# A change to a kernel

A Trainium2 kernel in Tile. Each change is traced through the code before it is run; then its result is given, and at the end why.

## The inputs

From the reference program:

~~~python
D_MODEL = 1024
BATCH = 1
SEQ = 1024
DEPTH = 1
CHUNK = 64
N_LEFT_CHUNKS = 8
HEAD_DIM = 64
N_HEADS_A = 8
N_HEADS_B = 8
WIDTH_A = N_HEADS_A * HEAD_DIM
WIDTH_B = N_HEADS_B * HEAD_DIM
MIX_WIDTH = WIDTH_A + WIDTH_B
MAX_REL = 128
Q_BLOCK = 128
D_FF = 2816
CONV_WIDTH = 3
EPS = 1e-6
NEG_INF = -1e30
kernel_name = "hybrid_chunked_stickbreaking_convffn"
_drawn_inputs = setup_inputs
def setup_inputs(seed: int = 0) -> dict:
    key = jax.random.key(seed)
    ks = jax.random.split(key, 16)
    f32 = jnp.float32
    x = jax.random.normal(ks[0], (BATCH, SEQ, D_MODEL), f32)
    norm1_g = 1.0 + 0.02 * jax.random.normal(ks[1], (DEPTH, D_MODEL), f32)
    w_in = jax.random.normal(ks[2], (DEPTH, D_MODEL, 3 * MIX_WIDTH), f32) * D_MODEL ** -0.5
    rel_bias = 0.1 * jax.random.normal(ks[3], (DEPTH, N_HEADS_A, 2 * MAX_REL + 1), f32)
    norm_a_g = 1.0 + 0.02 * jax.random.normal(ks[4], (DEPTH, WIDTH_A), f32)
    norm_b_g = 1.0 + 0.02 * jax.random.normal(ks[5], (DEPTH, WIDTH_B), f32)
    w_out = jax.random.normal(ks[6], (DEPTH, MIX_WIDTH, D_MODEL), f32) * MIX_WIDTH ** -0.5
    norm2_g = 1.0 + 0.02 * jax.random.normal(ks[7], (DEPTH, D_MODEL), f32)
    w_ffn_in = jax.random.normal(ks[8], (DEPTH, D_MODEL, 2 * D_FF), f32) * D_MODEL ** -0.5
    conv_w = jax.random.normal(ks[9], (DEPTH, CONV_WIDTH, 2 * D_FF), f32) * CONV_WIDTH ** -0.5
    conv_b = 0.01 * jax.random.normal(ks[10], (DEPTH, 2 * D_FF), f32)
    w_ffn_out = jax.random.normal(ks[11], (DEPTH, D_FF, D_MODEL), f32) * D_FF ** -0.5
    final_g = 1.0 + 0.02 * jax.random.normal(ks[12], (D_MODEL,), f32)
    return {"x": x, "norm1_g": norm1_g, "w_in": w_in, "rel_bias": rel_bias,
            "norm_a_g": norm_a_g, "norm_b_g": norm_b_g, "w_out": w_out,
            "norm2_g": norm2_g, "w_ffn_in": w_ffn_in, "conv_w": conv_w,
            "conv_b": conv_b, "w_ffn_out": w_ffn_out, "final_g": final_g}
def setup_inputs(seed=0):
    import zlib
    import numpy as np
    out = dict(_drawn_inputs(seed))
    spreads = {}
    factors = {'norm_a_g': 5.319, 'norm_b_g': 5.129, 'norm2_g': 5.023, 'conv_b': 8.0, 'final_g': 2.887}
    for name, (base, spread) in spreads.items():
        noise = np.random.default_rng([zlib.crc32(name.encode()), seed]).standard_normal(out[name].shape)
        drawn = base * np.exp(spread * noise) if base else spread * noise
        out[name] = __import__('jax').numpy.asarray(drawn.astype(out[name].dtype))
    for name, factor in factors.items():
        out[name] = (out[name] * factor).astype(out[name].dtype)
    return out
~~~

## The kernel

This version passes the check below. Parts that the changes do not touch are left out, as marked.

~~~python
from contextlib import ExitStack, contextmanager
import concourse.bass as bass
import concourse.tile as tile
from concourse import mybir
from concourse._compat import with_exitstack
from concourse.masks import make_identity
F32 = mybir.dt.float32
F32R = mybir.dt.float32r
BF16 = mybir.dt.bfloat16
AF = mybir.ActivationFunctionType
ALU = mybir.AluOpType
AX = mybir.AxisListType
P = 128
T = 1024
D = 1024
KT = 8
G = 2
GW = 512
FF = 2816
NF = FF // P
EPS = 1e-6
# ... lines 22 to 28 stand in the diff
POOLD = (2, 6)
POOLM = (2,)
RATE_B, LEAD_B = 32.0, 8.0
RATES_A, LEAD_A = (27.0, 27.0, 27.5, 28.5), 4.0
DRAIN = 1.6
PAUSE = 0.66
LATE = 3
SQ_LAG = 2
WARM = 10
TAIL_A = (6, 8, 4)
X2_TAGS = ("x0", "x1", "x2", "x3", "x4", "x5", "h0", "l0")
H2_TAGS = {0: ("x6", "x7")}
C_G1, C_G2, C_GY, C_GF, C_W0, C_W1, C_W2, C_CB, C_TB = 0, 8, 16, 24, 32, 76, 120, 164, 208
# ... lines 42 to 45 left out
def tile_hybrid_block(
# ... lines 47 to 54 left out
    w_up: bass.AP,
    w_dn: bass.AP,
    outT: bass.AP,
):
    nc = tc.nc
    V, S, PE, GP = nc.vector, nc.scalar, nc.tensor, nc.gpsimd
    cp = ctx.enter_context(tc.tile_pool(name="cp", bufs=1))
    wp = ctx.enter_context(tc.tile_pool(name="wp", bufs=2))
    ps = ctx.enter_context(tc.tile_pool(name="ps", bufs=2, space=bass.MemoryType.PSUM))
    dp = ctx.enter_context(tc.tile_pool(name="dp", bufs=1, space=bass.MemoryType.DRAM))
    pools = {}
    @contextmanager
    def stage(name):
        with tc.tile_pool(
            name=f"{name}p", bufs=2, space=bass.MemoryType.PSUM, reuse_waits="tile"
        ) as pools["psum"]:
            with tc.tile_pool(name=f"{name}s", bufs=2, reuse_waits="tile") as pools["sbuf"]:
                yield
    def big(name):
        return pools["psum"].tile([P, 2 * GW], F32, tag="big", name=name)
    def zbank(name):
        return pools["psum"].tile([P, GW], F32, tag="z", name=name, bufs=4)
    def med(name):
        return ps.tile([P, GW], F32, tag="med", name=name)
    def pj(name):
        return ps.tile([P, GW], F32, tag="pj", name=name)
# ... lines 81 to 84 left out
    def c1(off):
        return cst[:, off : off + 1]
# ... lines 87 to 119 left out
    def sub(out, a, b, eng=None):
        (eng or V).tensor_tensor(out=out, in0=a, in1=r32(b), op=ALU.subtract)
    def split(hi, lo, src, eng=None):
        S.copy(hi, src)
        sub(lo, src, hi, eng)
    def weights(src, name, pool=wp, tags=("wh", "wl"), eng=None, raw=None, lo_eng=None, bufs=None):
        if raw is None:
            raw = wp.tile([P, D], F32, tag="wr", name=f"{name}_r", bufs=1)
        if src is not None:
            (eng or nc.sync).dma_start(raw, src)
        hi = pool.tile([P, D], F32R, tag=tags[0], name=f"{name}_h", bufs=bufs)
        lo = pool.tile([P, D], F32R, tag=tags[1], name=f"{name}_l", bufs=bufs)
        split(hi, lo, raw, lo_eng)
        return hi, lo
    def rows(g):
        return slice(g * GW, (g + 1) * GW)
    def mm3(outs, wh, wl, sl, mh, ml, first, last, groups=(0, 1)):
        for i, (w, t) in enumerate(((wh, mh), (wh, ml), (wl, mh))):
            for o, g in zip(outs, groups):
                PE.matmul(
                    o, w[:, sl], t[:, rows(g)],
                    start=first and i == 0, stop=last and i == 2,
                )
    def cols(k):
        return slice(k * P, (k + 1) * P)
    def root(r, sums, width):
        S.activation(r, sums, AF.Sqrt, bias=eps, scale=1.0 / width)
        V.reciprocal(r, r)
    def totals(sums, nc_, name):
        o = med(f"{name}_ms")
        for n, s in enumerate(sums):
            for c in range(nc_):
                PE.matmul(
                    o[:, 2 * c : 2 * c + 2], s[:, cols(c)], ones[:, :2],
# ... lines 154 to 156 left out
    def rstd(sums, c0, c1, width, rn, name):
        root(rn[:, c0:c1], totals(sums, c1 - c0, name), width)
    def across(ob, rn, c0, c1):
        for c in range(c0, c1):
            PE.transpose(ob[:, cols(c - c0)], rn[:, c : c + 1].to_broadcast([P, P]), ident)
    def spread(rn, c0, c1, rb, name):
        ob = med(f"{name}_rb")[:, : (c1 - c0) * P]
        across(ob, rn, c0, c1)
        S.copy(rb, ob)
# ... lines 166 to 168 left out
    rn1 = one("rn1", "rn1", shape=(P, 8))
    rn2 = one("rn2", "rn2", shape=(P, 8))
    rn3 = one("rn3", "rn3", shape=(P, 8))
    with tc.tile_pool(name="kp", bufs=2) as kp:
        rb1 = kp.tile([P, T], F32, tag="rb", name="rb1", bufs=1)
        def work(tag, name, dt=F32):
            return pools["sbuf"].tile([P, 2 * GW], dt, tag=tag, name=name)
        def half_work(tag, name, dt=F32, bufs=4):
            return pools["sbuf"].tile([P, GW], dt, tag=tag, name=name, bufs=bufs)
        def slot(k, name, dt=F32):
            return one(f"x{k}", name, dt, pool=cp if k < 8 else kp) if k < 8 else kp.tile(
                [P, T], dt, tag=f"x{k}", name=name, bufs=1
            )
        pe_order = tc.manual_schedule(engines={PE.engine})
        pe_order.__enter__()
        start = stage("start")
        start.__enter__()
        zero = kp.tile([P, 2 * GW], BF16, tag="tmp", name="zero")
        V.memset(zero, 0.0)
        warm = pj("warm")
        for _ in range(WARM):
            PE.matmul(warm, zero[:, :P], zero[:, :GW], start=True, stop=True)
        def preload(src, name, tag, pool=wp, tags=("wh", "wl"), bufs=None):
            return weights(src, name, pool, tags, raw=work(tag, f"{name}_r"), bufs=bufs)
        halves = (slice(0, GW), slice(GW, T))
        raw = work("wa", "q0_r")
        pre = {12: (wp.tile([P, D], F32R, tag="wh", name="q0_h"), wp.tile([P, D], F32R, tag="wl", name="q0_l"))}
        t0 = slot(0, "xin0")
        nc.sync.dma_start(raw[:, halves[0]], w_in[12][:, halves[0]])
        nc.sync.dma_start(t0[:, halves[0]], xT[0][:, halves[0]])
# ... lines 199 to 237 left out
        V.tensor_tensor(out=sums[0], in0=sums[0], in1=sums[1], op=ALU.add)
        pre[0] = preload(w_v[0], "v0_0", "wa", kp, ("y1", "y2"), 1)
        pre[1] = preload(w_v[1], "v0_1", "wb", kp, ("x10", "x11"), 1)
        def project(ct, outs, name):
            wh, wl = weights(w_in[ct], name, lo_eng=GP)
# ... lines 243 to 287 left out
        def project_qk(n):
            base, p = (12, n) if n < 4 else (0, n - 4)
            for ct, what, stack in ((base + p, "q", stack_q), (base + 4 + p, "k", stack_k)):
                outs = [pj(f"{what}{n}_p{g}") for g in range(G)]
                wh, wl = weights(w_in[ct], f"{what}{n}", lo_eng=GP)
# ... lines 293 to 297 left out
                for i, (g, k) in enumerate(steps):
# ... lines 299 to 301 left out
                    last = count[g] == KT
# ... lines 303 to 307 left out
        def project_v(n):
# ... lines 309 to 312 left out
            for half_t in range(2):
                os = [pj(f"v{n}_p{half_t}_{i}") for i in range(2)]
# ... lines 315 to 335 left out
        class BlockB:
# ... lines 337 to 342 left out
            def scores(self):
                qa, qb, ka, kb, la, lb = qk_of[self.n]
                d, c0, w, nm = self.d, self.c0, self.w, self.nm
# ... lines 346 to 373 left out
            def suffix(self):
                j, nm, c0, w = self.j, self.nm, self.c0, self.w
# ... lines 376 to 394 left out
                    self.e = kp.tile([P, GW], F32, tag="eb", name=f"e{nm}")
                    S.activation(self.e[:, :w], tt[:, c0:], AF.Exp, scale=-1.0)
            def output(self):
                j, nm, c0, w = self.j, self.nm, self.c0, self.w
# ... lines 399 to 414 left out
            bias = kp.tile([P, 2, 2 * P], F32, tag="eb", name=f"bias{p}")
# ... lines 416 to 423 left out
        class BlockA:
# ... lines 425 to 430 left out
            def scores(self, h):
# ... lines 432 to 434 left out
                bias, qs, nm = bias_of[p], cols(i), f"a{p}_{i}_{h}"
# ... lines 436 to 457 left out
                pr = pools["sbuf"].tile([P, 5 * P], F32, tag="ws", name=f"p{nm}", bufs=3)
# ... lines 459 to 468 left out
            def turn(self, h):
                nk, nm = self.nk, f"a{self.p}_{self.i}"
                m = min(nk, 4)
                if h == 0:
                    self.pt = pools["sbuf"].tile([P, 10, P], F32, tag="pt", name=f"pt{nm}")
# ... lines 474 to 511 left out
        x2, yh, yl, yb_of, yq_of, bias_of = {}, {}, {}, {}, {}, {}
# ... lines 513 to 545 left out
        def out_b(dps, before_g1=()):
            for dp in dps:
                wh, wl = weights(w_out[dp], f"wob{dp}")
# ... lines 549 to 573 left out
        tc.keep_in_program_order(S.preload_act_table_set("natural_log_exp_and_others"))
        for st, o in ((stack_q, oq), (stack_k, ok)):
            for _ in st(0, [o[:, rows(g)] for g in range(G)]):
                pass
            next(v0)
        start.__exit__(None, None, None)
        at = {"qk": -1, "av": -1}
        def filler():
            yield from v0
            for n in range(1, 8):
                if n % 2 == 0:
                    while at["av"] < n - 3:
                        yield None
                    yield from project_v(n)
                while at["qk"] < n - 2:
                    yield None
                yield from project_qk(n)
            while at["qk"] < 6:
                yield None
            yield from out_b(range(LATE), prepare_b(rbb_of[0], 1))
            while at["qk"] < 7:
                yield None
            yield from out_b(range(LATE, 4))
        fill = filler()
        done = [0.0]
        def run(amount):
            done[0] -= amount
            while done[0] < 0:
                c = next(fill, None)
                if c is None:
# ... lines 604 to 606 left out
        def need(n):
            def missing():
                return len(qk_of.get(n, ())) < 6 or n not in v_of
            while missing():
                c = next(fill)
                if c is not None:
# ... lines 613 to 616 left out
        x2_d = [dp.tile([P, T], F32, tag=f"x2{d}", name=f"x2d{d}") for d in range(KT)]
        with stage("b"):
            blocks = [
                BlockB(n, g, j) for n in range(4) for g in range(G) for j in range(4 * g + 4)
            ]
            run(LEAD_B)
            for b in range(len(blocks) + 2):
                cur = blocks[b] if b < len(blocks) else None
                step = (cur.cost * RATE_B if cur else DRAIN) / 3
                if cur:
                    if cur.g == 0 and cur.j == 0:
                        need(cur.n)
                        yb_of[cur.n] = kp.tile([P, T], F32, tag=f"y{(0, 1, 2, 1)[cur.n]}", name=f"y{cur.n}", bufs=1)
                        at["qk"] = cur.n - 1
                    cur.scores()
                    if b == len(blocks) - 1:
                        at["qk"] = 3
# ... lines 634 to 637 left out
                if 0 <= b - 2 < len(blocks):
                    o = blocks[b - 2]
                    o.output()
                    if o.g == 1 and o.j == 7:
                        n, y = o.n, yb_of[o.n]
                        at["av"] = n
                        nc.sync.dma_start(spill[n], y)
                        for g in range(G):
                            S.activation(y[:, rows(g)], y[:, rows(g)], AF.Square)
# ... lines 647 to 650 left out
        a_stage.__enter__()
        blocks = [BlockA(p, i) for p in range(4) for i in range(KT)]
# ... lines 653 to 657 left out
        for b in range(len(blocks) + 2):
# ... lines 659 to 662 left out
            if b == len(blocks):
                at["qk"] = 7
            if cur and cur.i == 0:
                n, p = cur.n, cur.p
                at["qk"] = n - 1
                need(n)
            if b in (2, 3):
                g = b - 2
                V.tensor_copy(
                    rn2[:, 4 * g : 4 * g + 4], totals([yb_of[0][:, rows(g)]], 4, f"nb_{g}")
# ... lines 673 to 680 left out
            if cur and cur.p == 3 and cur.i in (3, 4):
                g = cur.i - 3
                V.tensor_copy(
                    rn3[:, 4 * g : 4 * g + 4], totals([sq_of[0][:, rows(g)]], 4, f"na_{g}")
# ... lines 685 to 687 left out
            for h in range(2):
# ... lines 689 to 691 left out
                if ending and h == 0:
                    ending.output()
                    if ending.i == 7:
                        at["av"] = ending.n
                    if ending.i % 4 == 3:
                        p, r = ending.p, rows(ending.i // 4)
                        yq = yq_of[p]
                        if p == 0:
                            if ending.i == 3:
                                sq_of[0] = kp.tile([P, T], F32, tag="y3", name="sq_a", bufs=1)
                            S.activation(sq_of[0][:, r], yq, AF.Square)
                        else:
                            S.activation(yq, yq, AF.Square)
# ... lines 705 to 711 left out
        for _ in range(TAIL_A[0]):
            next(fill, None)
        add_last(1)
        root(rn3, rn3, 512)
        rba = kp.tile([P, T], F32, tag="rb", name="rba", bufs=1)
        for _ in range(TAIL_A[1]):
            next(fill, None)
        for g in range(G):
            for _ in range(TAIL_A[2]):
                next(fill, None)
            spread(rn3, 4 * g, 4 * g + 4, rba[:, rows(g)], f"na_{g}")
        for _ in fill:
            pass
        def norm_part(d, r, accs, pool, name):
            x2_part(x2, d, r, accs, pool, name)
        def x2_part(x2, d, r, accs, pool, name, sq=None):
            own = KT - len(accs)
            if d == 0 or d > own:
                S.activation(accs[max(d - own, 0)], x2[d][:, r], AF.Square)
            else:
                if sq is None:
                    sq = pool.tile([P, GW], F32, tag="sq", name=f"{name}_sq{d}", bufs=1)
                sq = sq[:, : r.stop - r.start]
                S.activation(sq, x2[d][:, r], AF.Square)
                GP.tensor_tensor(out=accs[0], in0=accs[0], in1=sq, op=ALU.add)
        wa = [
            weights(w_out[4 + dp], f"woa{dp}", pool, (hi, lo), bufs=bufs)
            for dp, (pool, hi, lo, bufs) in enumerate((
                (wp, "wh", "wl", None), (wp, "wh", "wl", None),
                (kp, "x8", "x9", 1), (kp, "x10", "x11", 1),
            ))
        ]
# ... lines 744 to 770 stand in the diff
                nc.sync.dma_start(x2_d[d][:, rows(g)], x2[d][:, rows(g)])
# ... lines 772 to 781 stand in the diff
        lo, hi = halves
        def at(slot, name, dt=F32):
            pool = wp if slot == "wr" else fp if slot[0] == "s" else cp
            return pool.tile([P, T], dt, tag=slot, name=name, bufs=1)
        def minus(out, a, b, eng):
# ... lines 787 to 793 stand in the diff
        def conv(ct, o, t):
            S.activation(t, o, AF.Identity, bias=c1(C_CB + ct), scale=c1(C_W2 + ct))
            for lag, c in ((1, C_W1), (2, C_W0)):
                V.scalar_tensor_tensor(
                    out=t[:, lag:], in0=o[:, : T - lag], scalar=c1(c + ct),
                    in1=t[:, lag:], op0=ALU.mult, op1=ALU.add,
                )
        act_d = [dp.tile([P, T], F32, tag=f"a{f}", name=f"act{f}") for f in range(NF)]
        t3, tb, up_p, up_raw = [None] * 4, [None] * 4, {}, {}
        scratch = [at(f"s{12 + i}", f"scr{i}") for i in range(2)]
        RAWS = (("wr", "x3"), ("s4", "s5"))
        def load_up(f):
            up_raw[f] = [at(t, f"up{ct}_r") for t, ct in zip(RAWS[f % 2], (f, NF + f))]
            for t, ct in zip(up_raw[f], (f, NF + f)):
                nc.sync.dma_start(t, w_up[ct])
        def prepare_up(f):
            g, v = up_raw.pop(f)
            wh, wl = [wp.tile([P, D], F32R, tag=t, name=f"up{f}{t}") for t in ("wh", "wl")]
            split(wh, wl, g, V)
# ... lines 813 to 841 stand in the diff
            pair, r = {
                "b11": (hp2[k], lo), "t1": (hp2[k], hi), "b21": (hp2[k + 4], lo),
                "b22": (hp2[k + 4], hi), "t4": (tb[k], lo), "t2": (tb[k], hi),
            }[what]
            return pair[0][:, r], pair[1][:, r]
        def product(o, f, left, what, start=True):
            wh, wl = up_p[f].pop(left)
            for k in range(4):
                bh, bl = right(what, k)
                for i, (w, t) in enumerate(((wh, bh), (wh, bl), (wl, bh))):
                    PE.matmul(
                        o, w[:, cols(k)], t, start=start and k == 0 and i == 0,
                        stop=k == 3 and i == 2, skip_group_check=True,
                    )
        def finish(f, cg, cv):
            gt, vt = at("s9", f"gt{f}"), at(("s10", "l0")[f % 2], f"vt{f}")
            conv(f, cg, gt)
            conv(NF + f, cv, vt)
# ... lines 860 to 918 stand in the diff
            cg, cv = at("s7", f"cg{f}"), at("s8", f"cv{f}")
            r = halves[f % 2]
            u2, u3 = scratch[0][:, r], scratch[1][:, r]
            a, e = zbank(f"u{f}_a"), zbank(f"u{f}_e")
            p1 = fp.tile([P, GW], F32, tag="eb", name=f"p1_{f}", bufs=1)
            product(a, f, "a11", "b11")
            S.copy(p1, a)
            after(0)
            b = med(f"u{f}_b")
# ... lines 928 to 942 stand in the diff
            plus(cv[:, lo], u3, d, V)
            after(5)
            product(e, f, "s4", "b22", False)
            plus(cg[:, hi], u2, e, V)
            finish(f, cg, cv)
            after(6)
        dn_raw, where, n_piece, halves_of = {}, {}, [0], {}
        def load_down(p, what, slot):
            f = 2 * p + what // 2
            t = at(slot, f"dr{p}_{what}")
            nc.sync.dma_start(t, act_d[f] if what % 2 else w_dn[f])
            dn_raw[p, what], where[p, what] = t, slot
        def cut(src, name, eng):
            n = n_piece[0] % (RING + 4)
            n_piece[0] += 1
            if n < RING:
                return piece(src, name, eng)
            if (n - RING) % 2 == 0:
                halves_of[0] = [wp.tile([P, D], F32R, tag=t, name=f"{name}{t}") for t in ("wh", "wl")]
            h, l = [t[:, halves[(n - RING) % 2]] for t in halves_of[0]]
            split(h, l, src, eng)
            return h, l
        def prepare_down(entry):
            i, p = entry
            w0, x0 = dn_raw[p, 0], dn_raw[p, 1]
            w1, x1 = (dn_raw[p, 2], dn_raw[p, 3]) if i else (None, None)
            a, b, nm = None, None, f"{p}_{i}"
            if i == 0:
# ... lines 971 to 987 stand in the diff
                minus(b, b, x0[:, lo], V)
            else:
                a, b = w1[:, hi], x1[:, lo]
# ... lines 991 to 997 stand in the diff
            n = len(bank)
# ... lines 999 to 1015 stand in the diff
        def step_down(n=1):
            for _ in range(n):
                if "now" not in steps:
                    e = next(ready, None)
                    if e is None:
                        return
                    steps["now"], steps["entry"] = prepare_down(e), e
                    steps["half"] = 0
                next(steps["now"])
                steps["half"] += 1
# ... lines 1026 to 1031 stand in the diff
            if p < 5:
                free = {5: (1, 0), 6: (3, 2)}.get(i, ())
                if i == 6 and p:
                    return
                for n in free:
                    if waiting:
                        load_down(*waiting.pop(0), where[p, n])
# ... lines 1039 to 1045 stand in the diff
            for n, f in enumerate((2 * NP, 2 * NP + 1)):
                last_raw[f] = [at(where[1 + n, k], f"lr{f}_{k}") for k in (2, 3)]
# ... lines 1048 to 1054 stand in the diff
            ]
            res = [
                at(where[7, i], f"res{i}").rearrange("p (d t) -> p d t", d=4) for i in range(2)
            ]
            sqs = [at(where[8, i], f"n3_sq{i}") for i in range(2)]
            def final(c0, c_end):
                sl = slice(c0 * P, c_end * P)
                rstd([a[:, sl] for a in accs], c0, c_end, D, rn2, f"n3_{c0}")
                yield
                n = (c_end - c0) * P
                ob = zbank(f"n3_{c0}_rb")[:, :n]
                across(ob, rn2, c0, c_end)
                rb = fp.tile([P, GW], F32, tag="eb", name=f"n3_{c0}_rbs", bufs=1)[:, :n]
                S.copy(rb, ob)
                pool_d = POOLD if c_end == KT else POOLM
                for d in sorted(range(KT), key=lambda d: d not in pool_d):
                    x = x2[d][:, sl]
                    y = res[d // 4][:, d % 4, :] if c_end == KT else x
                    if d in pool_d:
                        GP.tensor_tensor(out=y, in0=x, in1=rb, op=ALU.mult)
                    else:
                        V.scalar_tensor_tensor(
                            out=y, in0=x, scalar=c1(C_GF + d), in1=ob, op0=ALU.mult, op1=ALU.mult
                        )
                    if c_end < KT:
                        nc.sync.dma_start(outT[d][:, sl], y)
                    if d not in pool_d:
                        yield
            def go(steps):
                for _ in range(steps):
                    while todo and next(todo[0], 1):
                        todo.pop(0)
            todo = []
            for c0, c_end in LAST:
                sl = slice(c0 * P, c_end * P)
                for d in range(KT):
                    o = (med if d % 2 else pj)(f"dnl_{d}_{c0}")[:, : (c_end - c0) * P]
                    for n, f in enumerate(chunk):
                        (wh, wl), (xh, xl) = last_w[f], last_x[f]
                        for i, (w, t) in enumerate(((wh, xh), (wh, xl), (wl, xh))):
                            PE.matmul(
                                o, w[:, cols(d)], t[:, sl], start=n == 0 and i == 0,
                                stop=n == len(chunk) - 1 and i == 2,
                            )
                    V.tensor_tensor(out=x2[d][:, sl], in0=x2[d][:, sl], in1=o, op=ALU.add)
                    x2_part(x2, d, sl, [a[:, sl] for a in accs], None, f"n3_{c0}", sqs[d % 2][:, :GW])
                    if d in (POOLD if c_end == KT else POOLM):
                        S.activation(x2[d][:, sl], x2[d][:, sl], AF.Copy, scale=c1(C_GF + d))
                    if d > 0:
                        go(2 if d == KT - 1 else 1)
                todo.append(final(c0, c_end))
# ... lines 1106 to 1115 stand in the diff
                nxt = prepare_up(f + 1)
                def after(n, nxt=nxt):
                    if n in (0, 1, 3, 4):
                        next(nxt)
            else:
                for n, slot in enumerate(("wr", "x3", "s4", "s5")):
                    load_down(0, n, slot)
                def after(n):
                    if n == 0:
                        step_down(2)
                    if n == 3:
                        for p, slots in ((1, ("s0", "s3")), (2, ("s11", "s6"))):
                            for k in range(2):
                                load_down(p, k, slots[k])
                    if n == 4:
                        for p, slots in ((3, ("x6", "x7")), (4, ("h1", "l1"))):
                            for k in range(2):
                                load_down(p, k, slots[k])
                        for p, slot in zip(range(1, 5), ("h2", "l2", "h3", "l3")):
                            load_down(p, 2, slot)
                        step_down(2)
                    if n == 5:
                        for p, slot in zip(range(1, 5), ("s1", "s2", "x0", "x4")):
                            load_down(p, 3, slot)
                        step_down(2)
            up_pair(f, after)
        u2n += [at(f"s{12 + i}", f"u2_{i}") for i in range(2)]
        for d, slot in enumerate(("h4", "l4", "h5", "l5", "h6", "l6", "h7", "l7")):
            x2n[d] = at(slot, f"x2n{d}")
# ... lines 1145 to 1150 stand in the diff
                if i == 2:
                    bank[c, i] = bank[c, 0]
                elif i in (3, 6):
                    bank[c, i] = bank[c, i - 2]
                else:
                    bank[c, i] = banks((i in (0, 2, 4)) == (c == 0))
                if (c, i) == (0, 2):
                    waiting += [(q, k) for q in range(5, 10) for k in (0, 1)]
                    for pair in early:
                        for slot in pair:
                            load_down(*waiting.pop(0), slot)
                    waiting += [(q, 2) for q in range(5, 10)] + [(q, 3) for q in range(5, 10)]
                if (c, i) == (1, 0):
                    load_last()
            o = bank[c, i]
            (xh, xl), (wh, wl) = dn_p.pop((i, p))
            for m in range(4):
                for j, (w, t) in enumerate(((wh, xh), (wh, xl), (wl, xh))):
                    PE.matmul(
                        o[m], w[:, cols(m)], t,
# ... lines 1171 to 1184 stand in the diff
def _layout(inputs):
    import numpy as np
    def a(name):
        return np.asarray(inputs[name])
    def cols(v):
        return v.reshape(-1, P).T
    def tiles(w):
        k, n = w.shape
        return w.reshape(k // P, P, n // P, P).transpose(2, 1, 0, 3).reshape(n // P, P, k)
    w_in = a("w_in")[0]
    w_v = np.concatenate([w_in[:, 2560:3072], w_in[:, 1024:1536]], axis=1)
    w_out = a("w_out")[0].reshape(2, 4, P, 4, 2 * P)[::-1].transpose(0, 3, 2, 1, 4).reshape(8, P, D)
    w_v = w_v.reshape(2, 4, P, 4, 2 * P).transpose(3, 0, 2, 1, 4).reshape(8, P, D)
# ... lines 1198 to 1200 left out
    consts = np.concatenate(
        [
            cols(a("norm1_g")[0]), cols(a("norm2_g")[0]), cols(a("norm_a_g")[0]),
            cols(a("norm_b_g")[0]), cols(a("final_g")), cols(conv_w[0]), cols(conv_w[1]),
            cols(conv_w[2]), cols(a("conv_b")[0]), np.broadcast_to(rel[:, -1], (P, 8)),
# ... lines 1206 to 1208 left out
    return {
        "xT": a("x")[0].T.reshape(KT, P, T),
# ... lines 1211 to 1215 left out
        "w_up": tiles(a("w_ffn_in")[0]),
        "w_dn": a("w_ffn_out")[0].reshape(NF, P, D),
    }
def kernel(**inputs):
# ... lines 1220 to 1224 left out
    for name, v in _layout(inputs).items():
        v = _np.ascontiguousarray(v)
        arrays[f"in_{name}_dram"] = v
        args.append(
            nc.dram_tensor(f"in_{name}_dram", v.shape, mybir.dt.from_np(v.dtype), kind="ExternalInput").ap()
        )
    out = nc.dram_tensor("out_0_dram", (KT, P, T), F32, kind="ExternalOutput").ap()
# ... lines 1232 to 1234 left out
    return _np.ascontiguousarray(r.results[0]["out_0_dram"].reshape(D, T).T)[None]
~~~

## The check

Each version is built for the chip and then run in the instruction-level simulator with its race detector on. The run must end, and the outputs must be finite and agree with the reference within bounds. A version can fail by a data race, a semaphore race, a deadlock, NaN or inf, wrong values, a read of memory that it has not written, or a refusal by the build. The simulator fills memory that was never written with NaN and refuses most reads of bytes that still belong to an earlier tile. Tile gives a tile its slot at its first write; tiles of one tag take their slots in the order in which the code first writes them, while other ready work may be reordered; a deadlock over slots is found when the kernel is built. The race detector takes semaphore waits and drains, with what follows from them, as order. Queue order serves between TensorE's matmuls and transposes, except in the row-tile case below; on another engine it does not order a compute instruction's write after an earlier compute instruction's read, whatever the distance. It also counts as data races, when nothing orders them, two engines on one PSUM bank and 32-partition quadrant, reads included; two matmuls from different row tiles of one tiling mode into one bank and quadrant; and two Pool instructions in which different Q7 cores both read or both write the same 16 partitions, the cores being counted from each operand's start partition. A wait on an engine's compute instruction covers its earlier compute instructions. Most reads of SBUF or PSUM bytes last written under another tensor's name are refused, padding included.

## Change 1, to the kernel above

~~~diff
--- before.py
+++ after.py
@@ -22,7 +22,8 @@
 NEG = -1e30
 EMAX = float(2.0 ** 60)
 K_ORDER = (tuple(range(8)), (0, 4, 1, 5, 2, 6, 3, 7))
-RING, AHEAD = 7, 4
+RING = 7
+POOL_I = (0, 3, 6)
 T_SLOTS = (("s0", "s1", "s2"), ("s3", "x0", "x4"), ("s11", "x1", "x5"), ("s6", "x2", "h0"))
 CHUNKS = (range(5), range(5, 10))
 LAST = ((0, 3), (3, 6), (6, 8))
@@ -744,27 +745,34 @@
         acc0 = kp.tile([P, 2 * GW], F32, tag="v", name="n2_acc0", bufs=4)
         accs = {0: [acc0[:, rows(i)] for i in range(2)]}
         hp2 = [None] * KT
-        def second_norm(g, pool):
+        def second_norm(g):
             r = rows(g)
-            rb2 = pool().tile([P, GW], F32, tag="eb", name=f"rb2_{g}", bufs=(2, 1)[g])
             rstd(accs[g], 4 * g, 4 * g + 4, D, rn1, f"n2_{g}")
             yield
-            spread(rn1, 4 * g, 4 * g + 4, rb2, f"n2_{g}")
-            for i, k in enumerate(K_ORDER[g]):
+            ob = med(f"n2_{g}_rb")
+            across(ob, rn1, 4 * g, 4 * g + 4)
+            for k in K_ORDER[g]:
                 if g == 0:
                     hp2[k] = hpair(k, "h2", H2_TAGS.get(k))
                 f = x2[k][:, r]
                 V.scalar_tensor_tensor(
-                    out=f, in0=f, scalar=c1(C_G2 + k), in1=rb2, op0=ALU.mult, op1=ALU.mult
+                    out=f, in0=f, scalar=c1(C_G2 + k), in1=ob, op0=ALU.mult, op1=ALU.mult
                 )
-                split(hp2[k][0][:, r], hp2[k][1][:, r], f, GP if g == 0 or i % 2 else V)
+                split(hp2[k][0][:, r], hp2[k][1][:, r], f)
                 yield
-        norms = [second_norm(0, lambda: kp), second_norm(1, lambda: pools["sbuf"])]
+        own_order = tc.manual_schedule(engines={V.engine, S.engine, GP.engine})
+        norms = [second_norm(g) for g in range(G)]
         up_w = {}
+        def first_weights(ct):
+            up_w[ct] = weights(None, f"up{ct}", raw=up_r[ct])
         for g in range(G):
             if g == 1:
                 at1 = wp.tile([P, 2 * GW], F32, tag="wr", name="n2_at1", bufs=1)
                 accs[1] = [at1[:, rows(i)] for i in range(2)]
+                up_r = {ct: kp.tile([P, D], F32, tag="v", name=f"up{ct}_r", bufs=4) for ct in (0, NF)}
+                for ct in (0, NF):
+                    nc.sync.dma_start(up_r[ct], w_up[ct])
+                own_order.__enter__()
             for d in range(KT):
                 for _ in out_part(*wa[d // 2], 0, d, g, "pa"):
                     pass
@@ -772,10 +780,8 @@
                 norm_part(d, rows(g), accs[g], kp, f"n2_{g}")
                 for _ in range((0, (1, 1, 1, 1, 1, 1, 1, 2)[d])[g]):
                     next(norms[0])
-        for ct in (0, NF):
-            raw = kp.tile([P, D], F32, tag="v", name=f"up{ct}_r", bufs=4)
-            up_w[ct] = weights(w_up[ct], f"up{ct}", raw=raw)
-        fh, fl = [a for a, _ in hp2], [b for _, b in hp2]
+                if g == 1 and d in (4, 6):
+                    first_weights((0, NF)[d // 2 - 2])
         a_stage.__exit__(None, None, None)
     with stage("ffn"):
         fp = pools["sbuf"]
@@ -787,7 +793,7 @@
             eng.tensor_tensor(out=out, in0=a, in1=b, op=ALU.subtract)
         def plus(out, a, b, eng):
             eng.tensor_tensor(out=out, in0=a, in1=b, op=ALU.add)
-        def piece(src, name, eng):
+        def piece(src, name, eng=None):
             h, l = [fp.tile([P, GW], F32R, tag=t, name=f"{name}{t}", bufs=RING) for t in ("ph", "pl")]
             split(h, l, src, eng)
             return h, l
@@ -813,29 +819,38 @@
             p = up_p[f] = {"a11": (wh[:, lo], wl[:, lo]), "a12": (wh[:, hi], wl[:, hi])}
             plus(v[:, lo], v[:, lo], v[:, hi], GP)
             minus(g[:, lo], v[:, lo], g[:, lo], GP)
-            p["s2"] = piece(g[:, lo], f"us2_{f}", GP)
+            if f > 2:
+                p["s2"] = piece(g[:, lo], f"us2_{f}", GP)
             minus(g[:, hi], g[:, hi], g[:, lo], V)
+            if f == 2:
+                p["s4"] = piece(g[:, hi], f"us4_{f}")
+                p["s2"] = piece(g[:, lo], f"us2_{f}")
+                yield
             minus(g[:, lo], v[:, hi], g[:, lo], V)
             p["s3"] = piece(g[:, lo], f"us3_{f}", GP)
-            yield
+            if f > 2:
+                yield
             p["s1"] = piece(v[:, lo], f"us1_{f}", GP)
-            yield
+            if f > 2:
+                yield
             p["a22"] = piece(v[:, hi], f"ua22_{f}", GP)
             yield
-            p["s4"] = piece(g[:, hi], f"us4_{f}", GP)
-            yield
+            if f > 2:
+                p["s4"] = piece(g[:, hi], f"us4_{f}", GP)
+                yield
+        def raw_t1(k):
+            return scratch[k // 2][:, halves[k % 2]]
         def combine(k):
-            a, b = x2[k], x2[k + 4]
-            minus(a[:, lo], a[:, hi], a[:, lo], V)
-            minus(a[:, hi], b[:, hi], a[:, hi], GP)
-            minus(b[:, hi], b[:, hi], a[:, lo], V)
+            a, b, t1 = x2[k], x2[k + 4], raw_t1(k)
+            minus(t1, a[:, hi], a[:, lo], V)
+            minus(a[:, hi], b[:, hi], a[:, hi], V)
+            minus(b[:, hi], b[:, hi], t1, V)
             minus(b[:, lo], b[:, lo], b[:, hi], V)
             s0, s1, s2 = T_SLOTS[k]
             t3[k] = at(s0, f"t3_{k}", F32R)
             tb[k] = [at(s, f"tb_{k}_{s}", F32R) for s in (s1, s2)]
-            split(*tb[k], b, V if k % 2 else GP)
-            split(t3[k][:, lo], t3[k][:, hi], a[:, hi], GP)
-            split(hp2[k][0][:, hi], hp2[k][1][:, hi], a[:, lo], V)
+            split(t3[k][:, lo], t3[k][:, hi], a[:, hi])
+            split(*tb[k], b)
         def right(what, k):
             if what == "t3":
                 return t3[k][:, lo], t3[k][:, hi]
@@ -860,59 +875,87 @@
             S.activation(gt, gt, AF.Silu)
             V.tensor_tensor(out=vt, in0=vt, in1=gt, op=ALU.mult)
             nc.sync.dma_start(act_d[f], vt)
-        def up_first(between):
+        def up_first():
             o = {(g, ct): zbank(f"u{ct}_{g}") for g in range(G) for ct in (0, NF)}
-            cg, cv = at("s7", "cg0"), at("s8", "cv0")
+            c = {f: (at("s7", f"cg{f}"), at("s8", f"cv{f}")) for f in (0,)}
             load_up(1)
-            nxt = prepare_up(1)
-            for g in range(G):
-                for n, ct in enumerate((0, NF)):
-                    wh, wl = up_w[ct]
-                    for i, k in enumerate(K_ORDER[g]):
-                        if g == 0:
-                            between(8 * n + i)
-                        mm3(
-                            [o[g, ct]], wh, wl, cols(k), hp2[k][0], hp2[k][1],
-                            i == 0, i == KT - 1, (g,),
-                        )
-                for ct, c in ((0, cg), (NF, cv)):
-                    S.copy(c[:, rows(g)], o[g, ct])
+            raws = up_raw.pop(1)
+            w1 = [[], []]
+            def weights1(n):
+                w1[n] += [piece(raws[n][:, r], f"up1_{n}{i}") for i, r in enumerate(halves)]
+            def plain(o, w, k, g, first, last, r=None):
+                wh, wl = w
+                for i, (a, t) in enumerate(((wh, 0), (wh, 1), (wl, 0))):
+                    PE.matmul(
+                        o, a[:, cols(k if r is None else r)], hp2[k][t][:, rows(g)],
+                        start=first and i == 0, stop=last and i == 2,
+                    )
+            n = 0
+            for ct in (0, NF):
+                for k in range(KT):
+                    if n == 4:
+                        next(norms[1])
+                        weights1(0)
+                    if 7 <= n <= 14:
+                        next(norms[1])
+                    plain(o[0, ct], up_w[ct], k, 0, k == 0, k == KT - 1)
+                    n += 1
+                S.copy(c[0][ct // NF][:, lo], o[0, ct])
+            for i, k in enumerate(K_ORDER[1]):
+                for ct in (0, NF):
+                    plain(o[1, ct], up_w[ct], k, 1, i == 0, i == KT - 1)
+            weights1(1)
+            combine(0)
+            for ct in (0, NF):
+                S.copy(c[0][ct // NF][:, hi], o[1, ct])
+            for k in (1, 2, 3):
+                combine(k)
+            load_up(2)
+            nxt = prepare_up(2)
             next(nxt)
+            finish(0, *c[0])
+            c[1] = (at("s7", "cg1"), at("s8", "cv1"))
+            for n, bank in enumerate((med, pj)):
+                os = [bank(f"u1_{n}{g}") for g in range(G)]
+                for k in range(KT):
+                    for g in range(G):
+                        plain(os[g], w1[n][k // 4], k, g, k == 0, k == KT - 1, k % 4)
+                for g in range(G):
+                    S.copy(c[1][n][:, rows(g)], os[g])
+                if n == 0:
+                    next(nxt)
             for k in range(4):
-                combine(k)
-                if k < 3:
-                    next(nxt)
-            load_up(2)
-            finish(0, cg, cv)
-        def up_second(nxt):
-            f = 1
-            cg, cv = at("s7", f"cg{f}"), at("s8", f"cv{f}")
-            u2, u3 = scratch[0][:, hi], scratch[1][:, hi]
-            u4 = scratch[1][:, lo]
-            a, a2, x = (zbank(f"u1_{n}") for n in ("a", "a2", "x"))
-            p1 = fp.tile([P, GW], F32, tag="eb", name="p1_1", bufs=1)
+                split(hp2[k][0][:, hi], hp2[k][1][:, hi], raw_t1(k))
+            return c[1]
+        def up_second(nxt, before):
+            f = 2
+            a, a2, x = (zbank(f"u2_{n}") for n in ("a", "a2", "x"))
+            p1 = fp.tile([P, GW], F32, tag="eb", name="p1_2", bufs=1)
             product(a, f, "a11", "b11")
             S.copy(p1, a)
-            next(nxt)
             product(a2, f, "a12", "b21")
+            product(x, f, "s4", "b22")
+            u2, u3, u4 = scratch[0][:, lo], scratch[1][:, lo], scratch[1][:, hi]
+            finish(1, *before)
+            cg, cv = at("s7", f"cg{f}"), at("s8", f"cv{f}")
             plus(cg[:, lo], p1, a2, V)
-            product(x, f, "s4", "b22")
-            b = med("u1_b")
+            b = med("u2_b")
             product(b, f, "s2", "t2")
             plus(u2, p1, b, V)
             next(nxt)
-            c = pj("u1_c")
+            c = pj("u2_c")
             product(c, f, "s3", "t3")
             plus(u3, u2, c, V)
             next(nxt)
-            e = zbank("u1_e")
+            e = zbank("u2_e")
             product(e, f, "s1", "t1")
             plus(cv[:, hi], u3, e, V)
             plus(u4, u2, e, V)
             next(nxt)
-            d = pj("u1_d")
+            d = pj("u2_d")
             product(d, f, "a22", "t4")
             plus(cv[:, lo], u3, d, V)
+            next(nxt)
             plus(cg[:, hi], u4, x, V)
             finish(f, cg, cv)
         def up_pair(f, after):
@@ -928,15 +971,15 @@
             product(b, f, "s2", "t2")
             plus(u2, p1, b, V)
             after(1)
-            product(a, f, "a12", "b21", False)
-            S.copy(cg[:, lo], a)
-            after(2)
             c = pj(f"u{f}_c")
             product(c, f, "s3", "t3")
             plus(u3, u2, c, V)
-            after(3)
+            after(2)
             product(e, f, "s1", "t1")
             plus(cv[:, hi], u3, e, V)
+            after(3)
+            product(a, f, "a12", "b21", False)
+            S.copy(cg[:, lo], a)
             after(4)
             d = pj(f"u{f}_d")
             product(d, f, "a22", "t4")
@@ -971,17 +1014,17 @@
                 a, b = w0[:, lo], x0[:, lo]
             elif i == 1:
                 a, b = w0[:, hi], x0[:, lo]
-                plus(a, a, w1[:, hi], GP)
+                plus(a, a, w1[:, hi], V)
                 minus(b, x0[:, hi], b, V)
             elif i == 2:
                 a, b = w1[:, lo], x1[:, lo]
-                minus(w0[:, lo], w0[:, hi], w0[:, lo], GP)
+                minus(w0[:, lo], w0[:, hi], w0[:, lo], V)
             elif i == 3:
                 a, b = w1[:, lo], x1[:, hi]
-                minus(a, a, w0[:, lo], GP)
+                minus(a, a, w0[:, lo], V)
             elif i == 4:
                 a, b = w0[:, hi], x0[:, hi]
-                minus(a, w1[:, hi], w0[:, lo], GP)
+                minus(a, w1[:, hi], w0[:, lo], V)
                 minus(b, x1[:, hi], b, V)
             elif i == 5:
                 a, b = w0[:, lo], x1[:, hi]
@@ -991,7 +1034,7 @@
                 minus(b, b, x1[:, hi], V)
             dn_p[entry] = [cut(b, f"dx{nm}", V)]
             yield
-            dn_p[entry].append(cut(a, f"dw{nm}", GP))
+            dn_p[entry].append(cut(a, f"dw{nm}", GP if i in POOL_I else V))
             yield
         dn_p, x2n, u2n, bank = {}, [None] * KT, [], {}
         def banks(which):
@@ -999,17 +1042,19 @@
             if which:
                 return [med(f"dm{n}_{i}") for i in range(2)] + [pj(f"dj{n}_{i}") for i in range(2)]
             return [zbank(f"dz{n}_{i}") for i in range(4)]
-        def collect(c, i, o):
-            for m in range(4):
-                if i in (0, 5):
-                    u = u2n[m // 2][:, halves[m % 2]]
-                    if (c, i) == (0, 0):
-                        S.copy(u, o[m])
-                    else:
-                        plus(u, u, o[m], V)
+        def collect(c, i, o, m):
+            if i in (0, 5):
+                u = u2n[m // 2][:, halves[m % 2]]
+                if (c, i) == (0, 0):
+                    S.copy(u, o[m])
                 else:
-                    x, r = {1: (4, hi), 2: (0, lo), 3: (0, hi), 4: (4, hi), 6: (4, lo)}[i]
-                    plus(x2n[x + m][:, r], x2n[x + m][:, r], o[m], V)
+                    plus(u, u, o[m], V)
+            else:
+                x, r = {1: (4, hi), 2: (0, lo), 3: (0, hi), 4: (4, hi), 6: (4, lo)}[i]
+                plus(x2n[x + m][:, r], x2n[x + m][:, r], o[m], V)
+        def spread_u2(d, r, m):
+            u = u2n[m // 2][:, halves[m % 2]]
+            plus(x2n[d + m][:, r], x2n[d + m][:, r], u, V)
         entries = [(c, i, p) for c, ps_ in enumerate(CHUNKS) for i in range(7) for p in ps_]
         ready = iter([(i, p) for _, i, p in entries])
         steps = {}
@@ -1026,6 +1071,7 @@
                 if steps["half"] == 2:
                     del steps["now"]
                     freed(*steps["entry"])
+        late = []
         early = [("x1", "x5"), ("x2", "h0"), ("s7", "s8"), ("s9", "s10")]
         waiting = []
         def freed(i, p):
@@ -1039,7 +1085,7 @@
             elif i == 5 and p in (5, 6):
                 f = 2 * NP + p - 5
                 last_x[f] = [at(where[p, n], f"lx{f}_{n}", F32R) for n in (1, 0)]
-                split(*last_x[f], last_raw[f][1], GP)
+                late.append(lambda f=f: split(*last_x[f], last_raw[f][1]))
         NP = 10
         last_w, last_x, last_raw = {}, {}, {}
         def load_last():
@@ -1048,7 +1094,7 @@
                 for t, src in zip(last_raw[f], (w_dn[f], act_d[f])):
                     nc.sync.dma_start(t, src)
                 last_w[f] = [at(where[3 + n, k], f"lw{f}_{k}", F32R) for k in (2, 3)]
-                split(*last_w[f], last_raw[f][0], GP)
+                late.append(lambda f=f: split(*last_w[f], last_raw[f][0]))
         def last_down(chunk, x2):
             accs = [
                 at(where[1 + i // 2, 2 + i % 2], f"n3_acc{i}") for i in range(4)
@@ -1106,10 +1152,12 @@
             go(20)
             for i in range(2):
                 nc.sync.dma_start(outT[4 * i : 4 * i + 4, :, sl].rearrange("d p t -> p d t"), res[i])
-        up_first(lambda k: next(norms[1]) if k == 4 or 7 <= k <= 14 else None)
-        nxt = prepare_up(2)
-        up_second(nxt)
-        for f in range(2, NF):
+        before = up_first()
+        load_up(3)
+        nxt = prepare_up(3)
+        up_second(nxt, before)
+        own_order.__exit__(None, None, None)
+        for f in range(3, NF):
             load = f + 1 < NF
             if load:
                 load_up(f + 1)
@@ -1145,6 +1193,8 @@
         step_down(2)
         for d in (4, 5, 6, 7, 0, 1, 2, 3):
             nc.sync.dma_start(x2n[d], x2_d[d])
+        down_order = tc.manual_schedule(engines={V.engine, S.engine, GP.engine})
+        down_order.__enter__()
         for n, (c, i, p) in enumerate(entries):
             ps_ = CHUNKS[c]
             if p == ps_[0]:
@@ -1171,14 +1221,20 @@
                         start=i in (0, 1, 4, 5) and p == ps_[0] and j == 0,
                         stop=p == ps_[-1] and j == 2, skip_group_check=True,
                     )
+            for _ in range(1 if n < len(entries) - 5 else 5):
+                if late:
+                    late.pop(0)()
             step_down(2)
             if p == ps_[-1]:
-                collect(c, i, o)
+                late += [lambda c=c, i=i, o=o, m=m: collect(c, i, o, m) for m in range(4)]
                 if (c, i) == (1, 5):
-                    for d, r in ((4, lo), (0, hi), (4, hi)):
-                        for m in range(4):
-                            u = u2n[m // 2][:, halves[m % 2]]
-                            plus(x2n[d + m][:, r], x2n[d + m][:, r], u, GP if m % 2 else V)
+                    late += [
+                        lambda d=d, r=r, m=m: spread_u2(d, r, m)
+                        for m in range(4) for d, r in ((0, hi), (4, lo), (4, hi))
+                    ]
+        for do in late:
+            do()
+        down_order.__exit__(None, None, None)
         with tc.manual_schedule(engines={V.engine, GP.engine}):
             last_down([2 * NP, 2 * NP + 1], x2n)
     pe_order.__exit__(None, None, None)
~~~

### Trace

1. Hunks, in order.
 - Constants: `AHEAD` goes, `POOL_I` arrives.
 - `second_norm`: `rb2` (tag `eb`) goes; V reads PSUM `ob` (tag `med`). First weights load through `up_r` (kp tag `v`) and are split at d=4 and 6.
 - `own_order` puts V, S and GP in program order from g=1 through `up_second`.
 - `piece`: `eng` becomes optional.
 - `prepare_up`: f=2 has its own order and two yields. `combine` keeps raw t1 in `scratch`.
 - `up_first`: f=0 and f=1 run plain; f=1 weights sit in ring pieces. `up_second` becomes f=2.
 - `up_pair`: a12 moves behind s1.
 - Down: some work goes from GP to V; `collect` runs per m; `late` defers collects and splits; `down_order` is manual.

2. `second_norm`. `in1=ob` is the only PSUM input, on V; `in0` and the scalar are in SBUF, so the operands are legal. `across` writes four 128-column blocks, the whole [128,512] of `ob`. Generator count: one step for `rstd`, then 8 for k. For g=0 the calls are 1×7+2 = 9. For g=1 they are n==4 plus n=7..14 = 9. Neither overruns, and every `hp2[k]` is complete. `ob` now holds one `med` slot of two through d=1..7. `out_part`'s body is unseen, but it is called for one g at a time; nothing printed asks for two `med` there.

3. First weights. `up_r` uses `v` with 4 buffers beside `acc0`: three tiles, the same set as before, written by DMA before `first_weights`. At d=4, `weights(None, ...)` takes the `wh` slot of `wa[0]`, last read at d=1; at d=6 that of `wa[1]`, last read at d=3. `(0, NF)[d // 2 - 2]` gives 0, then NF. Both reads are earlier in program order, so the manual order closes no cycle.

4. `up_first`, weights of f=1. Do the columns fit? `w1[n][k // 4]` picks the half and `cols(k % 4)` the block inside it; k=5 gives half 1, columns 128..255, which is 640..767 of the raw. That is correct. `weights1(0)` and `weights1(1)` both precede the f=1 matmuls. The four z banks are f=0's; f=1 takes two `med` and two `pj`, after `ob` was last read at n=14.

5. `combine` and slots. T_SLOTS[1] puts `tb_1` in x0 and x4, the homes of `x2[0]` and `x2[4]`. Could a deferred t1 be lost there? t1 is now in `scratch` (k=0: scr0 lo, ..., k=3: scr1 hi), and `split(hp2[k][0][:, hi], ..., raw_t1(k))` reads it after f=1's matmuls. So `combine(0)` has finished with x0 and x4 before `combine(1)` writes them. Likewise x1/x5 and x2/h0. `load_up(2)` takes x3 after `combine(3)`, and vt of f=1 takes l0 later still. The algebra matches the old one: t1, t3, b22−t1, b21−t2.

6. `scratch` again: `up_second` writes u2 in scr0 lo, u3 in scr1 lo and u4 in scr1 hi. All t1 splits precede these writes in program order, and Tile tracks the write after read. f=3 uses hi halves after u4's last read.

7. `prepare_up` yields. f=2: one after s2, one after a22; callers are `next(nxt)` after `load_up(2)` and at n==0, two. f=3: four yields, four calls in `up_second`. Later f: four yields, `n in (0, 1, 3, 4)`. No StopIteration. For f=2, s4 and s2 are cut before `g[:, lo]` becomes s3, so their values hold.

8. Ring of 7. Up1 pieces are 0..3; f=2 has s4=4, s2=5, s3=6, s1=7, a22=8. Pieces 7 and 8 reuse 0 and 1, whose matmuls (n=0) precede that `next`. f=3: 9 and 10 reuse 2 and 3 (n=1 done); 11 reuses s4 of f=2, used by x; 12 reuses s2, used by b; 13 reuses s3, used by c. Steady state: s1 of f+1 reuses s2 of f after b, a22 reuses s3 at after(3), s4 reuses s1 at after(4). `up_pair` now issues c before after(2) and e before after(3), so each holds. `wh` for f=2 takes up_w[0]'s slot and f=3 takes up_w[NF]'s, both last read in the g=1 loop.

9. z banks of `up_second`: a, a2, x, e are four of four, after the S copies of f=0. cg2 and cv2 are made after `finish(1, *before)`, so s7/s8 are free in program order. In `up_pair`, a keeps a11·b11 until `product(a, f, "a12", "b21", False)`; b, c and e use other banks, so the accumulation is intact. The last f loads s0/s3/s11/s6 at after(3), behind c; x6, x7, h1.. at after(4), behind e and a12; s1, s2, x0, x4 at after(5), behind d. `l0` stays vt's.

10. Deferred collects. i=2 adds onto bank i=0, so a late read would take the wrong sum. Collect(0,0) is appended after n=4 and popped at n=5..8; i=2 begins at n=10. A backlog: at n=35 `late` is four of (0,6) plus two weight splits. Pops 35..38 take the collects, 39 lw20, 40 lw21, 41..44 collect(1,0); i=2 begins at 45. That is exactly in time.

11. Second backlog. Eight half-steps run ahead, so entry 60 (i=5, p=5) is prepared at n=56. After 54, collect(1,3) pops at 55, 56, 57, 58; lx20 at 59, lx21 at 60; collect(1,4) at 61..64. i=6 accumulates on that bank from 65, again just in time. i=5 takes med/pj at 60, after collect(1,3) ended at 58. At n=64 there are 4 collects and 12 spreads; five pops an entry clear 16 by n=68. Collect(1,6) is flushed before `last_down`. Lambdas bind c, i, o, m, d, r and f.

12. Deferred splits and slots. `last_w` takes where[3..4, 2..3], which `freed` does not reload. `last_x` takes where[5..6, 1/0] after i=5, and i=6 uses w1 and x1 only. `accs` overlay `last_raw` after the flush. The three spreads cover the same (d, r) set as before, behind all of collect(1,5). Down pieces: 11 places, two per entry; at n the pieces 2n+8 and 2n+9 reuse 2n−3 and 2n−2, entries n−2 and n−1, already issued.

13. Engine rules. GP touches no PSUM: `collect` and the `combine` work are on V or S, and GP's cuts and adds are SBUF only. The Trainium skill states that GpSimd cannot touch PSUM. The moved sums have both SBUF inputs at partition 0, so no quadrant mismatch arises.

14. Weighing. Every slot reuse traced above has its last read earlier in program order, so among these V, S, GP and PE in manual order form no cycle. Values agree term by term. The riskiest access is the deferred collect before an accumulating bank, closed by `late.pop(0)()` with counts ending at n=44 and n=64. The residue is `out_part`'s unseen use of `med` beside the held `ob`. The forecast is a pass.

Verdict before the run: it passes the check (chance of passing: 84 in 100).

### Result

The version passed the check.

## Why change 1 passed

A near version deadlocked:

~~~text
DeadlockException: Deadlock detected!
Tile up24_r_7010 (needed by I-7012, InstDMACopy from kernel.py::814) is waiting for a slot of tag 'x3' of pool 'cp' (bufs=1); all of that tag's slots are held by x2_3_5922.
Tile n2_acc0_6382 (needed by I-6406, InstActivation from kernel.py::731) is waiting for a slot of tag 'v' of pool 'kp' (bufs=4); all of that tag's slots are held by up0_r_6385, up22_r_6386, yl2_5387, yl3_5968.
If the tiles on a line above must be live at the same time, raise bufs= for their tag or give some of them another tag.
  line 1288, in kernel: with tile.TileContext(nc, schedule_with_timeline_sim=True) as tc:
~~~

From that version to this one:

~~~diff
--- before.py
+++ after.py
@@ -766,11 +766,11 @@
         def first_weights(ct):
             up_w[ct] = weights(None, f"up{ct}", raw=up_r[ct])
-        up_r = {ct: kp.tile([P, D], F32, tag="v", name=f"up{ct}_r", bufs=4) for ct in (0, NF)}
-        for ct in (0, NF):
-            nc.sync.dma_start(up_r[ct], w_up[ct])
         for g in range(G):
             if g == 1:
                 at1 = wp.tile([P, 2 * GW], F32, tag="wr", name="n2_at1", bufs=1)
                 accs[1] = [at1[:, rows(i)] for i in range(2)]
+                up_r = {ct: kp.tile([P, D], F32, tag="v", name=f"up{ct}_r", bufs=4) for ct in (0, NF)}
+                for ct in (0, NF):
+                    nc.sync.dma_start(up_r[ct], w_up[ct])
                 own_order.__enter__()
             for d in range(KT):
~~~

The easiest place to break is tag `v` of `kp`, four slots. The near message names five tiles there: `yl2`, `yl3`, `n2_acc0`, `up0_r`, `up22_r`. Tile gives a slot at first write, in program order within a tag.

In the near version both `up_r` DMAs stand ahead of `for g in range(G):`, so they take the last two slots before `acc0` is first written by the Square activation of g=0. The message shows this: `n2_acc0` waits; `up0_r`, `up22_r`, `yl2` and `yl3` hold.

Likely cycle: `up_r` is freed only by `first_weights` at g=1, d=4 and 6. Its `wh` slot needs `wa[0]`'s last matmul at d=1. PE is in manual order, and before that stands `next(norms[0])` at d=0, whose `totals` reads `accs[0]`. The `x3` line, `up24_r` behind `x2_3`, is downstream: `load_up(2)` follows `combine(3)`.

Here the loads stand under `if g == 1:`, after every g=0 write of `acc0`. That leaves one slot for `up0_r`; `up22_r` can wait for `acc0`, last read by that `totals` at d=0, well before its split at d=6. The rule comes from the stated slot order and the message. The `yl` lines are left out.

On a chip. No chip run of this version is shown, and a pass in the simulator leaves that open.

The trace in hindsight. The forecast was right, but the deciding place was closed incompletely. Step 3 is false in its count, "three tiles, the same set as before": the near message puts at least five on `v`, with `yl2` and `yl3`, against four slots. It never asked whether `acc0` or `up_r` is written first; its `wh` argument (last reads at d=1 and d=3) is correct. Step 14 calls the late collects riskiest, where the near run broke on `v`.

Recounted and sound: nine generator steps, ring reuse in step 8, pops ending at n=44 and n=64, the 16 of n=64 cleared by n=68. The pass settles the doubt over unseen `out_part` and the held `ob` for the check. Step 2 rested on that left-out body.

To carry over. When a prefetch into a shared tag is moved earlier, count every tile on that tag, left-out ones included, and check that its first write stays behind the first write of any tile that must be consumed before the prefetch can be released.
